# A change to a kernel

A Trainium2 kernel in raw Bass. Each change is traced through the code before it is run; then its result is given, and at the end why.

## The inputs

From the reference program:

~~~python
D_MODEL = 2048
BATCH = 1
SEQ = 512
DEPTH = 1
DEC_BATCH = 8
DEC_SEQ = 1
PAST_LEN = 1024
PAGE_SIZE = 128
MIX_WIDTH = D_MODEL
HEAD_DIM = 128
SB_HEADS = (MIX_WIDTH // 2) // HEAD_DIM
CM_DIM = 128
CM_HEADS = (MIX_WIDTH - SB_HEADS * HEAD_DIM) // CM_DIM
SB_W = SB_HEADS * HEAD_DIM
CM_W = CM_HEADS * CM_DIM
IN_W = 3 * SB_W + 2 * CM_W
CHUNK = 128
Q_BLOCK = 128
D_FF = ((8 * D_MODEL // 3 + 255) // 256) * 256
PLE_DIM = 256
EPS = 1e-6
SB_SCALE = 1.0 / math.sqrt(HEAD_DIM)
SB_BIAS_MIN = 2.0
SB_BIAS_MAX = 8.0
kernel_name = "hymba_stickbreak_chunkmlp_decode_step"
_drawn_inputs = setup_inputs
def setup_inputs(seed: int = 0) -> dict:
    key = jax.random.key(seed)
    ks = jax.random.split(key, 32)
    n_pages = PAST_LEN // PAGE_SIZE
    n_used = DEC_BATCH * n_pages
    n_phys = n_used + max(1, n_used // 4)
    def nrm(k, shape, s):
        return jax.random.normal(k, shape, jnp.float32) * s
    def gain(k, shape):
        return 1.0 + 0.1 * jax.random.normal(k, shape, jnp.float32)
    page_table = jax.random.permutation(ks[4], n_phys)[:n_used].reshape(DEC_BATCH, n_pages).astype(jnp.int32)
    sb_bias = (-jnp.linspace(SB_BIAS_MIN, SB_BIAS_MAX, SB_HEADS, dtype=jnp.float32)[None, :]
               + nrm(ks[25], (DEPTH, SB_HEADS), 0.1))
    return {
        "x_prompt": nrm(ks[0], (BATCH, SEQ, D_MODEL), 1.0),
        "x_sample": nrm(ks[1], (DEC_BATCH, DEC_SEQ, D_MODEL), 1.0),
        "cache_k": nrm(ks[2], (DEPTH, n_phys, PAGE_SIZE, SB_HEADS, HEAD_DIM), 1.0),
        "cache_v": nrm(ks[3], (DEPTH, n_phys, PAGE_SIZE, SB_HEADS, HEAD_DIM), 1.0),
        "page_table": page_table,
        "p_prompt": nrm(ks[5], (DEPTH, BATCH, SEQ, PLE_DIM), 1.0),
        "p_sample": nrm(ks[6], (DEPTH, DEC_BATCH, DEC_SEQ, PLE_DIM), 1.0),
        "g_mix": gain(ks[7], (DEPTH, D_MODEL)),
        "w_in": nrm(ks[8], (DEPTH, D_MODEL, IN_W), D_MODEL ** -0.5),
        "g_q": gain(ks[9], (DEPTH, HEAD_DIM)),
        "g_k": gain(ks[10], (DEPTH, HEAD_DIM)),
        "sb_bias": sb_bias,
        "sgu_ln_g": gain(ks[11], (DEPTH, CM_HEADS, CM_DIM)),
        "sgu_ln_b": nrm(ks[12], (DEPTH, CM_HEADS, CM_DIM), 0.02),
        "w_s": nrm(ks[13], (DEPTH, CM_HEADS, CHUNK, CHUNK), CHUNK ** -0.5),
        "b_s": gain(ks[14], (DEPTH, CM_HEADS, CHUNK)),
        "g_out_sb": gain(ks[15], (DEPTH, SB_W)),
        "g_out_cm": gain(ks[16], (DEPTH, CM_W)),
        "w_out": nrm(ks[17], (DEPTH, MIX_WIDTH, D_MODEL), MIX_WIDTH ** -0.5),
        "g_ffn": gain(ks[18], (DEPTH, D_MODEL)),
        "w_gate": nrm(ks[19], (DEPTH, D_MODEL, D_FF), D_MODEL ** -0.5),
        "w_up": nrm(ks[20], (DEPTH, D_MODEL, D_FF), D_MODEL ** -0.5),
        "w_down": nrm(ks[21], (DEPTH, D_FF, D_MODEL), D_FF ** -0.5),
        "g_ple": gain(ks[22], (DEPTH, D_MODEL)),
        "w_ple_gate": nrm(ks[23], (DEPTH, D_MODEL, D_MODEL), D_MODEL ** -0.5),
        "w_ple_proj": nrm(ks[24], (DEPTH, PLE_DIM, D_MODEL), PLE_DIM ** -0.5),
    }
def setup_inputs(seed=0):
    import zlib
    import numpy as np
    out = dict(_drawn_inputs(seed))
    spreads = {}
    factors = {'sgu_ln_b': 2.908, 'g_ple': 4.359}
    for name, (base, spread) in spreads.items():
        noise = np.random.default_rng([zlib.crc32(name.encode()), seed]).standard_normal(out[name].shape)
        drawn = base * np.exp(spread * noise) if base else spread * noise
        out[name] = __import__('jax').numpy.asarray(drawn.astype(out[name].dtype))
    for name, factor in factors.items():
        out[name] = (out[name] * factor).astype(out[name].dtype)
    return out
~~~

## The kernel

This version passes the check below. Parts that the changes do not touch are left out, as marked.

~~~python
from collections import defaultdict, deque, namedtuple
from contextlib import ExitStack
import concourse.bass as bass
from concourse import mybir
F32 = mybir.dt.float32
F32R = mybir.dt.float32r
I32 = mybir.dt.int32
ALU = mybir.AluOpType
ACT = mybir.ActivationFunctionType
AXIS = mybir.AxisListType
P = 128
D_MODEL = 2048
PROMPT = 512
SAMPLES = 8
TOK = PROMPT + SAMPLES
HALF = TOK // 2
HEADS = 8
PAGES = 8
# ... lines 19 to 21 left out
SCALE = float(P) ** -0.5
KT = D_MODEL // P
# ... lines 24 to 26 left out
U_MLP = HEADS
U_KV = U_MLP + 2 * HEADS
U_OUT = U_KV + 2 * HEADS
U_OUT_SB = U_OUT + 8
# ... lines 31 to 48 left out
DOWN_COPIES = 5
PROJ_JOBS = 4
UNIT_JOBS = 7
DOWN_JOBS = 4 * UNIT_JOBS
CHUNK_COPIES = 4 * DOWN_COPIES
# ... lines 54 to 105 left out
def plan():
    items, end, sums, pairs = [], KT, 0, 0
    for c in range(FFN_CHUNKS):
        unit = U_LOOP + CHUNK_UNITS * (c - 1) if c else U_FFN
        for i, (a, b) in enumerate(((0, 2), (1, 3), (4, 6), (5, 7))):
            items.append(add_pair(pairs, end, sums, c, unit + a, unit + b))
            pairs, end, sums = pairs + 1, end + UNIT_JOBS, sums + 4
            if c and i == 0:
                items.append(add_down(c - 1, end, sums, unit + 8))
                end, sums = end + DOWN_JOBS, sums + 16
# ... lines 116 to 126 left out
def tiles_before(u):
    if u <= U_OUT:
        return u
    if u <= U_FFN:
        return T_OUT + 2 * (u - U_OUT)
    return T_FFN + u - U_FFN
X_PIECES = [0, 2, 4, 6, 8, 12, 16]
X_SQUARES = KT
FIRST_COLS = 2 * P
K_PER = (3, 2)
# ... lines 137 to 144 stand in the diff
K_MOST = 4
def k_period(j):
# ... lines 147 to 160 stand in the diff
def k_pages(period):
    return [j for j in range(N_PAGES) if k_period(j) == period]
K_SLOT = [j % 3 if j < K_WIDE else j % 2 for j in range(N_PAGES)]
def k_turn(j):
    return K_SLOT[:j].count(K_SLOT[j])
# ... lines 166 to 169 left out
def build(nc, w_units, x_t, p_t, cache_k, cache_v, page_table, g_mix, g_out, g_ffn, g_ple, g_q, g_k,
# ... lines 171 to 175 left out
    with ExitStack() as ctx:
        def sb(name, shape, dt=F32, where=ctx):
            return where.enter_context(nc.sbuf_tensor(name, shape, dt))
        def sem(name):
            return ctx.enter_context(nc.semaphore(name))
# ... lines 181 to 197 left out
        with ExitStack() as early:
# ... lines 199 to 201 left out
            acc = sb("acc", [P, HEADS * P], where=early)
            v_ring = sb("v_ring", [P, RING, HEADS * P], where=early)
# ... lines 204 to 218 left out
        with ExitStack() as early:
            q = sb("q", [P, HEADS, TOK], where=early)
            o_cm = sb("o_cm", [P, HEADS, TOK], where=early)
# ... lines 222 to 231 left out
        ones = sb("ones", [P, P])
# ... lines 233 to 238 left out
        with ExitStack() as mixer:
# ... lines 240 to 254 left out
            a_s = sb("a_s", [P, 3, PAGES * HEADS], where=mixer)
# ... lines 256 to 281 left out
        out_ps = ctx.enter_context(nc.psum_tensor("out_ps", [P, 4, 512], F32))
        pair_ps = ctx.enter_context(nc.psum_tensor("pair_ps", [P, 2, 512], F32))
        tok_mix = ctx.enter_context(nc.psum_tensor("tok_mix", [P, 2, 512], F32))
        tok_ps, mix_ps = tok_mix[:, 0, :], tok_mix[:, 1, :]
        def tile_ps(t):
            return out_ps[:, 2 * (t % 2):2 * (t % 2) + 2, 0:HALF]
# ... lines 288 to 296 stand in the diff
            return w_raw[:, slot // 2, slot % 2 * 2 * SUB:(slot % 2 + 1) * 2 * SUB]
        def raw(i):
            return raw_slot(LOADS[i].slot)
# ... lines 300 to 325 left out
        DOWN_BANKS = (bank_x, bank_z, bank_v, bank_x, bank_z, bank_y, bank_v)
# ... lines 327 to 334 left out
        w_in_first = sem("w_in_first")
        w_in_half = sem("w_in_half")
        gain_in = sem("gain_in")
# ... lines 338 to 344 stand in the diff
        p_in = sem("p_in")
        proj_out = [sem(f"proj_out{i}") for i in range(STAGES)]
        h_kept = [sem(f"h_kept{i}") for i in range(STAGES)]
# ... lines 348 to 356 left out
        x_hi_done = sem("x_hi_done")
# ... lines 358 to 366 left out
        a_s_done = sem("a_s_done")
# ... lines 368 to 380 left out
        x_lo_done = sem("x_lo_done")
# ... lines 382 to 409 left out
        x_r_ready = sem("x_r_ready")
        first_hi_done = sem("first_hi_done")
        first_lo_done = sem("first_lo_done")
# ... lines 413 to 418 stand in the diff
        sb_sum_done = sem("sb_sum_done")
        out_done = sem("out_done")
        ended = sem("ended")
# ... lines 422 to 444 left out
        def _(sp):
# ... lines 446 to 453 left out
            def load_q_rows(b):
                if b:
                    sp.wait_ge(k_used, PAGES * b)
# ... lines 457 to 489 left out
            for u in range(U_FFN):
                if u < U_FFN - 1:
                    load_unit(u + 3)
                if u == K_PERIOD - 1:
                    sp.wait_ge(pair_read, 1)
                    sp.dma_start(q_rows_dram, acc[0:SAMPLES, :]).then_inc(q_rows_out, 16)
# ... lines 496 to 500 left out
                if U_KV + 2 <= u <= U_OUT and u % 2 == 0:
                    i = (u - U_KV - 2) // 2
                    sp.wait_ge(norm_done, 2 * HEADS + i + 1)
                    sp.dma_start(k_t[i], k_head[:, :]).then_inc(k_out, 16)
                    sp.wait_ge(out_read, U_KV + 2 * i + 2)
                    sp.dma_start(v_t[i], y[:, 1, :]).then_inc(v_out, 16)
                if u == U_KV + 2:
                    sp.wait_ge(cm_done, HEADS)
                    sp.dma_start(chunk_v_t, chunk_v[:, :, :]).then_inc(chunk_out, 16)
# ... lines 510 to 517 stand in the diff
                    sp.wait_ge(sb_sum_done, 1)
                    sp.dma_start(h[:, H_PAGES:KT, :], x_t[:, H_PAGES:KT, :]).then_inc(h_in[2], 16)
                if u == U_OUT_SB:
                    sp.dma_start(p_raw[:, :, :], p_t).then_inc(p_in, 16)
                if u > U_OUT_SB:
                    for k in range(2 * (u - U_OUT_SB - 1), 2 * (u - U_OUT_SB)):
# ... lines 524 to 528 left out
            def load(i):
# ... lines 530 to 534 left out
                else:
                    sp.wait_ge(out_done, value)
# ... lines 537 to 579 left out
        def _(pool):
            steps = [0]
            def chained(ins):
                steps[0] += 1
                ins.then_inc(pool_step, 1)
                pool.wait_ge(pool_step, steps[0])
            pool.memset(ones[:, :], 1.0).then_inc(ones_built, 1)
# ... lines 587 to 592 left out
            chained(pool.affine_select(out=causal[:, :], in_=ones[:, :], compare_op=ALU.is_gt, fill=0.0,
                                       base=0, pattern=[[1, P]], channel_multiplier=-1))
            chained(pool.affine_select(out=ident[:, :], in_=ones[:, :], compare_op=ALU.is_equal,
                                       fill=0.0, base=0, pattern=[[-1, P]], channel_multiplier=1))
            pool.memset(one[:, :], 1.0).then_inc(built, 1)
            pool.wait_ge(consts_in, CONSTS * 16)
            pool.affine_select(out=w_mix[:, :, :], in_=w_mix[:, :, :], compare_op=ALU.is_ge, fill=0.0,
                               base=0, pattern=[[0, HEADS], [1, P]], channel_multiplier=-1)\
# ... lines 601 to 613 stand in the diff
                if done is pool_step:
                    chained(ins)
# ... lines 616 to 624 stand in the diff
            for j in range(V_SLOTS):
                load_v(j)
            for _, kind, i in sorted(jobs):
                if kind == "load":
                    load_v(i)
                elif kind == "mlp":
                    pool.wait_ge(cm_done, i + 1)
                    add_squares(o_cm[:, i, :], cm_r, slice(0, TOK), cm_sum_done if i == HEADS - 1 else pool_step)
                else:
                    pool.wait_ge(tok_read, reads_before("av", U_KV + 3 + 2 * i) + 1)
                    add_squares(q[:, i, 0:PROMPT], sb_r, slice(0, PROMPT))
            pool.wait_ge(v_read, len(V_UNITS))
# ... lines 637 to 639 left out
            def sum_squares(n, k, square):
                pool.wait_ge(sq_done, X_SQUARES + 3 * HEADS + n * KT + k + 1)
                if k:
                    ins = pool.tensor_tensor(h_sum[:, :], h_sum[:, :], square, ALU.add)
                else:
                    ins = pool.tensor_copy(h_sum[:, :], square)
                ins.then_inc(h_sum_done, 1)
# ... lines 647 to 655 left out
            for n in range(FFN_CHUNKS - 1):
                extra = ALU.add if n else ALU.bypass
                for u in range(4):
# ... lines 659 to 661 left out
                    sums, copies = 8 * n + 2 * u, CHUNK_COPIES * n + DOWN_COPIES * u
                    pool.wait_ge(sums_staged, sums + 1)
                    send(0, residual(u, 0, 0))
                    pool.wait_ge(sums_staged, sums + 2)
# ... lines 666 to 677 left out
            for i in range(DOWN_STAGES):
                pool.wait_ge(h_added[i], 16 * (FFN_CHUNKS - 1) * DOWN_SLOT.count(i))
            for row, half in ((1, 1), (0, 1), (1, 0)):
                pool.dma_start(quarter(row, half), sums_of(q_dram), accum_op=ALU.add).then_inc(merged, 16)
# ... lines 682 to 684 left out
        def _(act):
# ... lines 686 to 688 left out
            def chained(ins):
                steps[0] += 1
                ins.then_inc(act_step, 1)
                act.wait_ge(act_step, steps[0])
            def high_w(u, j):
                cols = slice(j * 8 * P, (j + 1) * 8 * P)
                act.activation(w_hi[:, u % 2, cols], w_raw[:, u % 2, cols], ACT.Copy).then_inc(hi_done, 1)
            def split_w(u):
                act.wait_ge(w_in[u % 2], 16 * (u // 2 + 1))
                if u >= 2:
                    act.wait_ge(out_done, tiles_before(u - 1))
                for j in range(2):
                    high_w(u, j)
            def split(dst, src, gain):
                act.activation(dst, src, ACT.Copy, scale=gain).then_inc(x_hi_done, 1)
# ... lines 704 to 709 left out
            def rstd(n):
# ... lines 711 to 714 left out
                act.activation(sq[:, :], sq[:, :], ACT.Exp, scale=-0.5).then_inc(rstd_done, 1)
# ... lines 716 to 719 left out
            def logits(i):
# ... lines 721 to 723 left out
                chained(act.activation(z[:, 0:1024], pair_flat, ACT.Identity, bias=bias[:, i:i + 1],
                                       scale=SCALE))
                act.activation(z[:, 1024:CELLS], mix_ps[:, 0:CELLS - 1024], ACT.Identity,
                               bias=bias[:, i:i + 1], scale=SCALE).then_inc(z_done, 1)
            def take_turned(u):
                act.wait_ge(turned, turns.index(u) + 1)
                act.activation(v_tok[:, :, :].rearrange("p c n -> p (c n)"), tok_ps[:, :], ACT.Copy)\
                    .then_inc(tok_read, 1)
            def take_attention(i):
                act.wait_ge(av_ready, i + 1)
                act.activation(q[:, i, 0:PROMPT], tok_ps[:, :], ACT.Copy).then_inc(tok_read, 1)
            def soften(jobs):
                for l, zz, _ in jobs:
                    chained(act.activation(l, zz, ACT.Abs))
                for l, _, _ in jobs:
                    chained(act.activation(l, l, ACT.Exp, scale=-1.0))
                for l, _, done in jobs:
                    act.activation(l, l, ACT.Ln, bias=one[:, 0:1]).then_inc(done, 1)
            def weights_of_sample(u):
                if u - 1 in SUM_END:
                    b = SUM_END.index(u - 1)
                    act.wait_ge(arg_s_done, b + 1)
# ... lines 746 to 751 stand in the diff
                act.wait_ge(z_s_done, SUM_END.index(u) + 1)
                return [(soft_s[:, :], z_s[:, :], soft_s_done)]
            def square_residual(k):
                act.wait_ge(h_final, k + 1)
                act.activation(f[:, k, :], h[:, k, :], ACT.Square).then_inc(sq_done, 1)
            def weigh_residual(k):
# ... lines 758 to 761 left out
                act.activation(f[:, k, :], h[:, k, :], ACT.Copy, scale=gain_ffn[:, k:k + 1]).then_inc(f_done, 1)
            load_ln_exp()
            act.wait_ge(gain_in, 16)
            for k in range(KT):
                if k in X_PIECES:
                    act.wait_ge(x_in[X_PIECES.index(k)], 16)
# ... lines 768 to 788 left out
            act.activation(x_r[:, :], x_r[:, :], ACT.Exp, scale=-0.5).then_inc(x_r_ready, 1)
            for u in range(1, U_FFN):
# ... lines 791 to 824 left out
                elif u < U_OUT and u % 2 == 1:
# ... lines 826 to 830 left out
                        act.wait_ge(arg_done, i)
                        act.activation(z[:, :], z[:, :], ACT.Exp).then_inc(a_done, 1)
                        weights_of_sample(u)
# ... lines 834 to 839 stand in the diff
                    i = (u - U_KV - 2) // 2
                    if u == U_OUT:
                        act.wait_ge(out_done, U_OUT)
                        for k in range(HEADS):
                            split(x_hi[:, HEADS + k, :], o_cm[:, k, :], gain_out[:, HEADS + k:HEADS + k + 1])
# ... lines 845 to 853 left out
                elif u == U_OUT + 2:
                    split_w(u + 1)
                    act.wait_ge(arg_done, HEADS)
                    act.activation(z[:, :], z[:, :], ACT.Exp).then_inc(a_done, 1)
                else:
# ... lines 859 to 864 stand in the diff
                        if k >= 2:
                            weigh_residual(k - 2)
                if u == U_OUT_SB + 2:
                    act.wait_ge(p_in, 16)
                    act.wait_ge(v_out, 16 * HEADS)
                    for k in range(2):
                        act.activation(p_hi[:, k, :], p_raw[:, k, :], ACT.Copy).then_inc(p_hi_done, 1)
                if u == CM_ROOT:
                    root(1, HEADS * P, cm_r[:, :])
                    load_ln_exp()
# ... lines 875 to 880 stand in the diff
            def take_proj(n):
                act.wait_ge(ended, n + 1)
                if n >= STAGES:
                    act.wait_ge(proj_out[n % STAGES], 16 * (n // STAGES))
                act.activation(halves(proj_stage[:, n % STAGES, :]), tile_ps(n), ACT.Copy).then_inc(proj_taken, 1)
            def high_op(i, g, src, built_at):
                act.wait_ge(op_built, built_at + g + 1)
                act.activation(ops[i][0][:, 4 * g:4 * g + 4, :], src, ACT.Copy).then_inc(op_hi_done, 1)
            def after_end(end):
                act.wait_ge(ended, end)
            def high(job, dst, src):
                act.wait_ge(ended, FREED[job])
                act.activation(dst, src, ACT.Copy).then_inc(hi_done, 1)
            def high_pair(item, k):
# ... lines 895 to 899 left out
                else:
                    act.wait_ge(w_summed, item.sums + {1: 1, 2: 3, 4: 2, 5: 4}[k])
                    high(job, slot(w_hi, job), raw(item.loads + 1) if k == 4 else w_sum[:, :])
            def high_down(item, k):
# ... lines 904 to 911 left out
                elif i == 2:
                    act.wait_ge(w_summed, item.sums + 4 * u + 2)
                    high(job, as_blocks(slot(w_hi, job)), blocks_of(h0 + 1, 0))
                else:
                    act.wait_ge(w_summed, item.sums + 4 * u + {1: 1, 3: 3, 4: 4}[i])
# ... lines 917 to 923 left out
            def copy_part(n, acc):
                act.activation(part[:, n, :], acc, ACT.Copy).then_inc(copied, 1)
            def pair_of_tiles(item, acc, begun=False):
# ... lines 927 to 929 left out
                if not begun:
# ... lines 931 to 934 left out
                    if up and item.n % 4 == 1 and item.downs:
                        for i in range(STAGES, DOWN_STAGES):
                            act.wait_ge(h_added[i], 16 * item.downs * DOWN_SLOT.count(i))
# ... lines 938 to 940 left out
                    if building:
                        c = (v - 1) % 2
                        act.wait_ge(act_built, 4 * (v - 1) + 2)
                        act.activation(t13[0][:, :, c, :], halves(yg[:, 0, :]), ACT.Copy).then_inc(act_hi_done, 1)
# ... lines 945 to 948 left out
                    if building:
                        act.wait_ge(act_built, 4 * (v - 1) + 4)
                        act.activation(t24[0][:, :, c, :], yg[:, :, 0:HALF], ACT.Copy).then_inc(act_hi_done, 1)
# ... lines 952 to 963 left out
                if up:
                    act.wait_ge(up_done, v + 1)
                    c = v % 2
                    if v < BUILT_UPS:
                        act.activation(b11[0][:, c, :], yg[:, 0, 0:HALF], ACT.Copy).then_inc(act_hi_done, 1)
# ... lines 969 to 1070 left out
            act.activation(h_r[:, :], h_r[:, :], ACT.Exp, scale=-0.5).then_inc(root_done, 1)
# ... lines 1072 to 1078 left out
        def _(dve):
            count = {}
            def chained(ins, done=vec_step):
                count[done.name] = count.get(done.name, 0) + 1
                ins.then_inc(done, 1)
                dve.wait_ge(done, count[done.name])
# ... lines 1085 to 1090 left out
            def low_x(slot, src, gain):
                n_split[0] += 1
                dve.wait_ge(x_hi_done, n_split[0])
                dve.scalar_tensor_tensor(out=x_lo[:, slot, :], in0=src, scalar=gain, in1=x_hi[:, slot, :],
                                         op0=ALU.mult, op1=ALU.subtract).then_inc(x_lo_done, 1)
# ... lines 1096 to 1102 left out
            def take(t, dst, r):
                dve.wait_ge(out_done, t + 1)
                chained(dve.tensor_tensor(halves(dst), tile_ps(t), halves(r), ALU.mult), out_read)
            def score_page(j):
                b, pg = divmod(j, PAGES)
# ... lines 1108 to 1114 left out
                if pg == PAGES - 1:
                    dve.wait_ge(k_used, j + 1)
                    if b:
                        dve.wait_ge(a_s_done, b)
# ... lines 1119 to 1123 left out
            def keep_sample(b):
                dve.wait_ge(soft_s_done, b + 1)
                chained(dve.scalar_tensor_tensor(out=keep_s[:, :], in0=z_s[:, :], scalar=0.0,
                                                 in1=soft_s[:, :], op0=ALU.max, op1=ALU.add))
                chained(dve.scalar_tensor_tensor(out=z_s[:, :], in0=z_s[:, :], scalar=0.0,
                                                 in1=soft_s[:, :], op0=ALU.min, op1=ALU.subtract))
                def page(x, pg):
                    return x[:, pg * HEADS:(pg + 1) * HEADS]
                chained(dve.tensor_copy(page(soft_s, PAGES - 2), page(keep_s, PAGES - 1)))
                for pg in range(PAGES - 3, -1, -1):
# ... lines 1134 to 1149 stand in the diff
                chained(dve.tensor_tensor(z_s[:, :], z_s[:, :], tok_ps[:, 0:PAGES * HEADS], ALU.subtract),
                        tok_read)
                chained(dve.tensor_copy(dot_pad[:, :], z_s[:, 0:1]), arg_s_done)
            def diagonal(x):
                return x[:, 0:PROMPT].rearrange("p (c n) -> p c n", c=4)
            causal4 = causal[:, :].unsqueeze(1).to_broadcast([P, 4, P])
# ... lines 1156 to 1174 left out
            def out_tile(n, r):
                m = n % KT
                if n in (0, H_KEYS, H_PAGES):
                    dve.wait_ge(h_in[(0, H_KEYS, H_PAGES).index(n)], 16)
# ... lines 1179 to 1204 left out
            for u in range(1, U_FFN):
                t = u - 1
                pages = waiting + k_pages(u)
                later_pages = [j for j in pages[1:] if j % PAGES == 0]
                n_now = min(pages.index(later_pages[0]) if later_pages else len(pages), K_MOST)
                pages, waiting = pages[:n_now], pages[n_now:]
# ... lines 1211 to 1214 left out
                if u <= U_OUT:
                    if t > U_KV and t % 2 == 1 and t > U_KV + 2:
                        dve.wait_ge(v_out, 16 * ((t - U_KV - 1) // 2))
# ... lines 1218 to 1260 left out
                elif u <= U_OUT and u % 2 == 0:
                    i = (u - U_KV - 2) // 2
                    if u == U_OUT:
                        for k in range(HEADS):
                            low_x(HEADS + k, o_cm[:, k, :], gain_out[:, HEADS + k:HEADS + k + 1])
                    low_w(u + 1, 0)
# ... lines 1267 to 1272 stand in the diff
                else:
                    if u > U_OUT:
                        low_w(u + 1, 0)
                        low_w(u + 1, 1)
                    if u == U_OUT + 1:
                        keep_head(HEADS - 1)
                if u == U_OUT + 2:
                    exponents(HEADS - 1)
                    mask_weights(HEADS - 1)
                if U_KV < u < U_OUT and u % 2 == 1:
# ... lines 1283 to 1286 left out
                    if i:
                        exponents(i - 1)
                        if u - 1 in SUM_END:
                            weigh_sample(SUM_END.index(u - 1))
                        score_next()
                        mask_weights(i - 1)
# ... lines 1293 to 1299 stand in the diff
                if u in SB_SPLITS:
                    for k in SB_SPLITS[u]:
                        low_x(k, q[:, k, :], gain_out[:, k:k + 1])
                if u in SUM_END and u <= U_KV:
# ... lines 1304 to 1309 stand in the diff
                        dve.tensor_tensor(p_lo[:, k, :], p_raw[:, k, :], p_hi[:, k, :], ALU.subtract)\
                            .then_inc(p_lo_done, 1)
                if u >= U_OUT:
                    out_tile(2 * (u - U_OUT), cm_r if u < U_OUT_SB else sb_r)
# ... lines 1314 to 1339 left out
            def down_sums(item, u, n):
                h0, total = item.loads + 2 * u, as_blocks(down_sum(u))
                if n == 0:
# ... lines 1343 to 1346 left out
                    dve.wait_ge(w_summed, item.sums + 4 * u + 1)
# ... lines 1348 to 1354 left out
            def begin(item, stage):
# ... lines 1356 to 1379 left out
                elif stage == 2:
                    low_pair(item, 1)
                    dve.wait_ge(w_summed, item.sums + 1)
# ... lines 1383 to 1391 left out
            def join(dst, x, w):
                dve.tensor_tensor(dst, x, w, ALU.add).then_inc(joined, 1)
# ... lines 1394 to 1576 left out
        def _(pe):
            def block_products(u, blk, t, hi, lo, first, last):
                cols = slice(blk * P, (blk + 1) * P)
                terms = ((w_hi, hi), (w_hi, lo), (w_lo, hi))
                for n, (w, x) in enumerate(terms):
                    for a in range(2):
                        mm = pe.matmul(out_ps[:, 2 * (t % 2) + a, 0:HALF], w[:, u % 2, cols],
# ... lines 1584 to 1609 left out
            def sum_features(x, ready, done, reader):
                pe.wait_ge(ready, done)
                wait_free(pair_free, reader)
                for a in range(2):
                    mm = pe.matmul(pair_ps[:, a, 0:HALF], ones[:, :], x[:, a * HALF:(a + 1) * HALF],
# ... lines 1615 to 1618 left out
            def turn(src, u, ready, done):
                pe.wait_ge(ready, done)
                pe.wait_ge(tok_read, reads_before("turn", u))
                for c in range(4):
                    mm = pe.transpose(tok_ps[:, c * P:(c + 1) * P], src[:, c * P:(c + 1) * P], ident[:, :])
                mm.then_inc(turned, 1)
            def mix(i):
# ... lines 1626 to 1628 left out
                for c in range(4):
                    mm = pe.matmul(mix_ps[:, c * P:(c + 1) * P], v_tok[:, c, :], w_mix[:, i, :],
                                   start=True, stop=True)
                mm.then_inc(mixed, 1)
            def scores(i):
# ... lines 1634 to 1636 left out
                for kb in range(4):
                    key = k_head[:, kb * P:(kb + 1) * P]
                    mm = pe.matmul(pair_flat[:, DIAG(kb)], key, q[:, i, kb * P:(kb + 1) * P],
                                   start=True, stop=True)
                for kb in range(3):
# ... lines 1642 to 1644 left out
                    mm = pe.matmul(dst, key, q[:, i, PROMPT - n:PROMPT], start=True, stop=True)
                mm.then_inc(z_ready, 1)
            def sum_later(i):
# ... lines 1648 to 1651 left out
                pe.matmul(pair_flat[:, 512:1024], later[:, :], keep[:, 512:1024], start=True, stop=False,
                          skip_group_check=True)
                for col, src in ((512, keep[:, DIAG(1)]), (640, soft[:, P:2 * P]),
                                 (768, soft[:, 2 * P:3 * P]), (896, keep[:, DIAG(3)])):
                    pe.matmul(pair_flat[:, col:col + P], ones[:, :], src, start=False, stop=col == 896,
                              skip_group_check=True)
                pe.matmul(mix_ps[:, 0:256], later[:, :], keep[:, 1024:CELLS], start=True, stop=False,
                          skip_group_check=True)
                pe.matmul(mix_ps[:, 0:P], ones[:, :], keep[:, DIAG(2)], start=False, stop=False,
                          skip_group_check=True)
                pe.matmul(mix_ps[:, P:2 * P], ones[:, :], soft[:, 0:P], start=False, stop=True,
                          skip_group_check=True).then_inc(later_ready, 1)
            def attend(i, u):
# ... lines 1665 to 1669 left out
                for kb in range(3):
                    n = (3 - kb) * P
                    mm = pe.matmul(tok_ps[:, PROMPT - n:PROMPT], v_tok[:, kb, :], z[:, OFF[kb]:OFF[kb] + n],
                                   start=False, stop=kb == 2, skip_group_check=True)
                mm.then_inc(av_ready, 1)
            def weigh_values(j, u):
                b, pg = divmod(j, PAGES)
# ... lines 1677 to 1691 stand in the diff
                n = (PAGES - 1) * HEADS
                pe.matmul(tok_ps[:, 0:PAGES * HEADS], later[:, :], keep_s[:, :], start=True, stop=False,
                          skip_group_check=True)
                pe.matmul(tok_ps[:, 0:n], ones[:, :], soft_s[:, 0:n], start=False, stop=True,
                          skip_group_check=True).then_inc(later_s_ready, 1)
            def in_operand(b):
                return x_hi[:, b, :], x_lo[:, b, :]
            unit(0, 1, in_operand, each=lambda b: pe.wait_ge(x_lo_done, b + 1))
            pe.wait_ge(built, 1)
            for u in range(1, U_FFN):
                between = {}
# ... lines 1703 to 1719 left out
                elif u <= U_OUT:
                    between[8] = lambda u=u: turn(y[:, 1, :], u, out_read, u)
                    if u == CM_ROOT:
                        between[10] = lambda: sum_features(cm_r, cm_sum_done, 1, (root_done, 2))\
                            .then_inc(x_sum_ready, 1)
                elif u == U_OUT + 2:
                    between[10] = lambda: attend(HEADS - 1, U_OUT + 1)
                elif u == SB_ROOT:
                    between[2] = lambda: sum_features(sb_r, sb_sum_done, 1, (root_done, 3))\
# ... lines 1729 to 1734 stand in the diff
                    unit(u, 1, in_operand, between=between)
                else:
                    slot0 = HEADS if u < U_OUT_SB else 0
                    n0 = KT if u < U_OUT_SB else KT + HEADS
                    unit(u, 2, lambda b: in_operand(slot0 + b % 8), between=between,
                         each=(lambda b: pe.wait_ge(x_lo_done, n0 + b % 8 + 1))
                         if u in (U_OUT, U_OUT_SB) else None)
                if u == 2:
                    sum_head(1)
                elif u == U_MLP:
                    pe.wait_ge(norm_done, HEADS)
                    wait_free(pair_free, (pair_read, 1))
                    for hd in range(HEADS):
                        mm = pe.transpose(pair_flat[0:SAMPLES, hd * P:(hd + 1) * P], q[:, hd, PROMPT:TOK],
                                          ident[:, :])
                    mm.then_inc(q_rows_ready, 1)
# ... lines 1751 to 1760 left out
            def plain_block(job, b, tile, hi, lo, first, last):
                cols = slice(b * P, (b + 1) * P)
                w_h, w_l = slot(w_hi, job)[:, cols], slot(w_lo, job)[:, cols]
                for n, (w, x) in enumerate(((w_h, hi), (w_h, lo), (w_l, hi))):
                    for a in range(2):
                        mm = pe.matmul(tile[:, a, :], w, x[:, a * HALF:(a + 1) * HALF],
                                       start=first and n == 0, stop=last and n == 2)
                if last:
                    mm.then_inc(ended, 1)
            def product(item, k, acc, fresh):
# ... lines 1771 to 1773 left out
                for g in range(GROUPS):
# ... lines 1775 to 1778 left out
                    for n, (w, x) in enumerate(((w_h, hi), (w_h, lo), (w_l, hi))):
                        mm = pe.matmul(acc, w, x[:, g, :], start=fresh and g == 0 and n == 0,
                                       stop=g == GROUPS - 1 and n == 2, skip_group_check=True)
                mm.then_inc(ended, 1)
# ... lines 1783 to 1812 left out
            def down_tiles(item):
                pair0 = 4 * (item.n + 1)
                pe.wait_ge(act_lo_done, lows_of_up(2 * (item.n + 1)))
                for k in range(DOWN_JOBS):
                    u, i = k // UNIT_JOBS, DOWN_ORDER[k % UNIT_JOBS]
                    job = item.jobs + k
                    sums, copies = 8 * item.n + 2 * u, CHUNK_COPIES * item.n + DOWN_COPIES * u
# ... lines 1820 to 1840 left out
                    for a in range(2):
                        for c in range(2):
# ... lines 1843 to 1845 left out
                            for n, (w, x) in enumerate(((w_h, hi), (w_h, lo), (w_l, hi))):
                                mm = pe.matmul(DOWN_BANKS[i][:, a, :], w, x, start=fresh and c == 0 and n == 0,
# ... lines 1848 to 1850 left out
            for n in range(KT):
# ... lines 1852 to 1860 left out
                if n == 1:
# ... lines 1862 to 1864 left out
                    for a in range(2):
                        half = slice(a * HALF, (a + 1) * HALF)
                        pe.matmul(pair_ps[:, a, 0:HALF], ones[:, :], h_sum[:, half], start=True, stop=False)
                        mm = pe.matmul(pair_ps[:, a, 0:HALF], ones[:, :], f[:, KT - 1, half], start=False, stop=True)
# ... lines 1869 to 1982 left out
~~~

## The check

Each version is built for the chip and then run in the instruction-level simulator with its race detector on. The run must end, and the outputs must be finite and agree with the reference within bounds. A version can fail by a data race, a semaphore race, a deadlock, NaN or inf, wrong values, a read of memory that it has not written, or a refusal by the build. The simulator fills memory that was never written with NaN and refuses most reads of bytes that still belong to an earlier tile. The race detector takes semaphore waits and drains, with what follows from them, as order. Queue order serves between TensorE's matmuls and transposes, except in the row-tile case below; on another engine it does not order a compute instruction's write after an earlier compute instruction's read, whatever the distance. It also counts as data races, when nothing orders them, two engines on one PSUM bank and 32-partition quadrant, reads included; two matmuls from different row tiles of one tiling mode into one bank and quadrant; and two Pool instructions in which different Q7 cores both read or both write the same 16 partitions, the cores being counted from each operand's start partition. A wait on an engine's compute instruction covers its earlier compute instructions. Most reads of SBUF or PSUM bytes last written under another tensor's name are refused, padding included.

## Change 1, to the kernel above

~~~diff
--- before.py
+++ after.py
@@ -137,8 +137,8 @@
 CONSTS = 11
 RING = 2
 CM_ROOT = U_OUT - 2
-SB_ROOT = U_OUT + 5
-SB_SPLITS = {U_OUT_SB - 3 + i: range(3 * i, min(3 * i + 3, HEADS)) for i in range(3)}
+SB_ROOT = U_OUT + 7
+SB_SPLITS = {U_OUT_SB - 2: range(0, 5), U_OUT_SB - 1: range(5, HEADS)}
 K_PERIOD = 10
 K_WIDE = K_PER[0] * (U_KV - K_PERIOD)
 N_PAGES = SAMPLES * PAGES
@@ -147,14 +147,31 @@
     return K_PERIOD + j // K_PER[0] if j < K_WIDE else U_KV + (j - K_WIDE) // K_PER[1]
 LAST_K = [k_period(PAGES * b + PAGES - 1) for b in range(SAMPLES)]
 SUM_END = [p + 1 + (p + 1) % 2 for p in LAST_K]
-V_FIRST = [16, 19, 22, 25, 28, 31, 34, 38]
+V_FIRST = [16, 19, 22, 25, 28, 31]
 V_SLOTS = 3
+O_SLOTS = 4
+BY_TENSOR = len(V_FIRST)
+N_TENSOR = BY_TENSOR * PAGES
+SIXTH, SEVENTH = N_TENSOR, N_TENSOR + PAGES
+WEIGH_UNIT = dict(zip(range(SIXTH, N_PAGES), (35, 35, 36, 36, 37, 37, 38, 38) + (39, 39, 41, 41, 42, 43, 43, 44)))
+ADD_UNIT = dict(zip(range(SIXTH, N_PAGES), (35, 35, 36, 36, 37, 37, 38, 38) + (40, 40, 42, 42, 43, 44, 44, 45)))
+V_REDUCE = {39: BY_TENSOR, 45: BY_TENSOR + 1}
+V_SLOT = [j % V_SLOTS for j in range(SIXTH + 1)] + [1 + n % 2 for n in range(PAGES - 1)] + [2, 1, 4, 5, 6, 4, 5, 6]
+V_TOTAL = {BY_TENSOR: V_SLOT[SIXTH], BY_TENSOR + 1: V_SLOTS}
 def v_unit(j):
+    return V_FIRST[j // PAGES] + j % PAGES // 3
+def v_pages(u):
+    return [j for j in range(N_TENSOR) if v_unit(j) == u]
+def v_freed(j):
+    return v_unit(j) if j < N_TENSOR else ADD_UNIT[j]
+def v_turn(j):
+    return V_SLOT[:j].count(V_SLOT[j])
+def v_before(j):
+    return max((i for i in range(j) if V_SLOT[i] == V_SLOT[j]), default=None)
+def added(j):
     b, pg = divmod(j, PAGES)
-    return V_FIRST[b] + pg // 3
-def v_pages(u):
-    return [j for j in range(SAMPLES * PAGES) if v_unit(j) == u]
-V_UNITS = [u for u in range(V_FIRST[0], V_FIRST[-1] + 3) if v_pages(u)]
+    return (PAGES - 1) * (b - BY_TENSOR) + pg
+V_UNITS = sorted([(u, b) for b in range(BY_TENSOR) for u in range(V_FIRST[b], V_FIRST[b] + 3)] + list(V_REDUCE.items()))
 DIAG = lambda kb: slice(kb * P, (kb + 1) * P)
 OFF = {0: 512, 1: 1024, 2: 896}
 CELLS = 1280
@@ -288,9 +305,15 @@
         def k_slot(j):
             return k_third[:, :] if K_SLOT[j] == 2 else k_ring[:, K_SLOT[j], :]
         def v_slot(j):
-            return acc[:, :] if j % V_SLOTS == RING else v_ring[:, j % V_SLOTS, :]
-        def o_s_ps(u):
-            return out_ps[:, 2 * ((tiles_before(u + 1) - 1) % 2) + 1, HALF:HALF + HEADS]
+            return v_place(V_SLOT[j])
+        def v_place(i):
+            if i >= V_SLOTS:
+                first = (i - V_SLOTS) * HEADS * P
+                return o_cm[:, :, :].rearrange("p h n -> p (h n)")[:, first:first + HEADS * P]
+            return acc[:, :] if i == RING else v_ring[:, i, :]
+        def o_s_ps(u, b):
+            first = HALF + HEADS * (b % 2)
+            return out_ps[:, 2 * ((tiles_before(u + 1) - 1) % 2) + 1, first:first + HEADS]
         def raw_slot(slot):
             if slot == RAW_SLOTS - 1:
                 return w_fifth[:, :]
@@ -338,7 +361,7 @@
         consts_in = sem("consts_in")
         table_in = sem("table_in")
         k_in = [sem(f"k_in{i}") for i in range(3)]
-        v_in = [sem(f"v_in{i}") for i in range(V_SLOTS)]
+        v_in = [sem(f"v_in{i}") for i in range(V_SLOTS + O_SLOTS)]
         q_rows_out = sem("q_rows_out")
         q_rows_in = sem("q_rows_in")
         h_in = [sem(f"h_in{i}") for i in range(3)]
@@ -413,6 +436,10 @@
         ones_built = sem("ones_built")
         pool_step = sem("pool_step")
         v_used = sem("v_used")
+        v_weighed = sem("v_weighed")
+        v_added = sem("v_added")
+        total_used = sem("total_used")
+        v_scaled = sem("v_scaled")
         v_read = sem("v_read")
         h_sum_done = sem("h_sum_done")
         cm_sum_done = sem("cm_sum_done")
@@ -510,8 +537,10 @@
                 if u == LAST_K[-1] + 3:
                     sp.wait_ge(z_s_done, SAMPLES)
                     sp.dma_start(h[:, 0:H_KEYS, :], x_t[:, 0:H_KEYS, :]).then_inc(h_in[0], 16)
-                if u == V_UNITS[-1] + 2:
-                    sp.wait_ge(v_used, N_PAGES)
+                if u == U_OUT:
+                    sp.wait_ge(v_used, N_TENSOR)
+                    sp.wait_ge(total_used, 1)
+                    sp.wait_ge(v_added, added(SEVENTH + 1))
                     sp.dma_start(h[:, H_KEYS:H_PAGES, :], x_t[:, H_KEYS:H_PAGES, :]).then_inc(h_in[1], 16)
                 if u == U_OUT + 4:
                     sp.wait_ge(av_ready, HEADS)
@@ -601,13 +630,18 @@
                 .then_inc(built, 1)
             def load_v(j):
                 page = pool.value_load(table[0:1, j:j + 1], min_val=0, max_val=N_PHYS - 1)
-                if j >= V_SLOTS:
-                    pool.wait_ge(v_used, j - V_SLOTS + 1)
-                elif j % V_SLOTS == RING:
+                before = v_before(j)
+                if before is None and V_SLOT[j] >= V_SLOTS:
+                    pool.wait_ge(x_lo_done, KT + HEADS)
+                elif before is not None and before < N_TENSOR:
+                    pool.wait_ge(v_used, before + 1)
+                elif before is not None:
+                    pool.wait_ge(v_added, added(before))
+                elif V_SLOT[j] == RING:
                     pool.wait_ge(q_rows_out, 16)
                 pool.dma_start(v_slot(j),
                                cache_v[bass.ds(page, 1), :, :].rearrange("a p n -> (a p) n"))\
-                    .then_inc(v_in[j % V_SLOTS], 16)
+                    .then_inc(v_in[V_SLOT[j]], 16)
             def add_squares(x, total, cols, done=pool_step):
                 chained(pool.tensor_tensor(pool_sq[:, cols], x, x, ALU.mult))
                 ins = pool.tensor_tensor(total[:, cols], total[:, cols], pool_sq[:, cols], ALU.add)
@@ -616,9 +650,11 @@
                 else:
                     ins.then_inc(done, 1)
                     pool.wait_ge(done, 1)
-            jobs = [(v_unit(j - V_SLOTS) + 0.8, "load", j) for j in range(V_SLOTS, N_PAGES)]
+            freed = [U_OUT - 0.3 if v_before(j) is None else v_freed(v_before(j)) for j in range(V_SLOTS, N_PAGES)]
+            jobs = [(freed[j - V_SLOTS] + 0.8, "load", j) for j in range(V_SLOTS, N_PAGES)]
             jobs += [(U_MLP + 3.5 + 2 * i, "mlp", i) for i in range(HEADS)]
-            jobs += [(U_KV + 3.7 + 2 * i, "attention", i) for i in range(HEADS)]
+            jobs += [(U_KV + 3.7 + 2 * i, "attention", i) for i in range(HEADS - 1)]
+            jobs += [(U_OUT + 3.9, "attention", HEADS - 1)]
             pool.wait_ge(table_in, 16)
             pool.wait_ge(x_lo_done, KT)
             pool.wait_ge(sq_done, X_SQUARES)
@@ -746,6 +782,19 @@
                     if b >= 3:
                         act.wait_ge(v_used, PAGES * (b - 2))
                     act.activation(a_s[:, b % 3, :], z_s[:, :], ACT.Exp).then_inc(a_s_done, 1)
+            def weigh_page(j):
+                b, pg = divmod(j, PAGES)
+                act.wait_ge(a_s_done, b + 1)
+                act.wait_ge(v_in[V_SLOT[j]], 16 * (v_turn(j) + 1))
+                for hd in range(HEADS):
+                    values = v_slot(j)[:, hd * P:(hd + 1) * P]
+                    at = pg * HEADS + hd
+                    ins = act.activation(values, values, ACT.Copy, scale=a_s[:, b % 3, at:at + 1])
+                ins.then_inc(v_scaled, 1)
+            def weigh_pages(u):
+                for j in range(SEVENTH, N_PAGES):
+                    if WEIGH_UNIT[j] == u:
+                        weigh_page(j)
             def sample_job(u):
                 if u not in SUM_END:
                     return []
@@ -834,6 +883,7 @@
                     rstd(2 * HEADS + i)
                     if not i:
                         weights_of_sample(u)
+                    weigh_pages(u)
                     if i:
                         take_attention(i - 1)
                 elif u <= U_OUT:
@@ -859,6 +909,8 @@
                     split_w(u + 1)
                 if u == U_OUT + 3:
                     take_attention(HEADS - 1)
+                if u > U_OUT:
+                    weigh_pages(u)
                 if u > U_OUT_SB:
                     for k in range(2 * (u - U_OUT_SB - 1), 2 * (u - U_OUT_SB)):
                         square_residual(k)
@@ -875,6 +927,8 @@
                 if u == SB_ROOT:
                     root(2, HEADS * P, sb_r[:, :])
                     load_ln_exp()
+                if u == min(SB_SPLITS):
+                    act.wait_ge(v_read, len(V_UNITS))
                 if u in SB_SPLITS:
                     for k in SB_SPLITS[u]:
                         split(x_hi[:, k, :], q[:, k, :], gain_out[:, k:k + 1])
@@ -1134,16 +1188,37 @@
                     chained(dve.tensor_tensor(page(soft_s, pg), page(soft_s, pg + 1), page(keep_s, pg + 1),
                                               ALU.add), keep_s_done if pg == 0 else vec_step)
             def take_values(u):
-                if u not in V_UNITS:
-                    return
-                b = v_pages(u)[0] // PAGES
-                dve.wait_ge(out_done, tiles_before(u + 1))
-                sums = q[:, :, PROMPT + b]
-                if u == V_FIRST[b]:
-                    dve.tensor_copy(sums, o_s_ps(u)).then_inc(v_read, 1)
-                else:
-                    dve.wait_ge(v_read, V_UNITS.index(u))
-                    dve.tensor_tensor(sums, sums, o_s_ps(u), ALU.add).then_inc(v_read, 1)
+                for n, (v_u, b) in enumerate(V_UNITS):
+                    if v_u == u:
+                        dve.wait_ge(out_done, tiles_before(u + 1))
+                        sums = q[:, :, PROMPT + b]
+                        if b >= BY_TENSOR or u == V_FIRST[b]:
+                            dve.tensor_copy(sums, o_s_ps(u, b)).then_inc(v_read, 1)
+                        else:
+                            dve.wait_ge(v_read, n)
+                            dve.tensor_tensor(sums, sums, o_s_ps(u, b), ALU.add).then_inc(v_read, 1)
+            def weigh_page(j):
+                b, pg = divmod(j, PAGES)
+                dve.wait_ge(v_in[V_SLOT[j]], 16 * (v_turn(j) + 1))
+                values = v_slot(j).rearrange("p (h d) -> p h d", h=HEADS)
+                weights = a_s[:, b % 3, pg * HEADS:(pg + 1) * HEADS].unsqueeze(2).to_broadcast([P, HEADS, P])
+                if pg == 0:
+                    dve.wait_ge(a_s_done, b + 1)
+                chained(dve.tensor_tensor(values, values, weights, ALU.mult), v_weighed)
+            def add_page(j):
+                b, pg = divmod(j, PAGES)
+                if b > BY_TENSOR:
+                    dve.wait_ge(v_scaled, pg + 1)
+                if j == SEVENTH + 1:
+                    dve.wait_ge(x_lo_done, KT + HEADS)
+                total = v_place(V_TOTAL[b])
+                chained(dve.tensor_tensor(total, v_slot(j - 1) if pg == 1 else total, v_slot(j), ALU.add), v_added)
+            def pages_of(u):
+                for j in range(SIXTH, N_PAGES):
+                    if j < SEVENTH and WEIGH_UNIT[j] == u:
+                        weigh_page(j)
+                    if ADD_UNIT[j] == u and j % PAGES:
+                        add_page(j)
             def weigh_sample(b):
                 dve.wait_ge(later_s_ready, b + 1)
                 count[tok_read.name] = reads_before("later", SUM_END[b])
@@ -1267,6 +1342,7 @@
                     low_w(u + 1, 1)
                     score_next()
                     if u < U_OUT:
+                        pages_of(u)
                         keep_head(i)
                     if u in SUM_END:
                         keep_sample(SUM_END.index(u))
@@ -1293,7 +1369,7 @@
                     if i:
                         dve.wait_ge(k_out, 16 * i)
                     normalise(2 * HEADS + i, k_head[:, :], y[:, t % 2, :], gain_k[:, 0:1])
-                if u == CM_ROOT:
+                if u == CM_ROOT + 1:
                     invert(1, cm_r[:, :])
                 if u == SB_ROOT:
                     invert(2, sb_r[:, :])
@@ -1304,6 +1380,8 @@
                     keep_sample(SUM_END.index(u))
                 while pages:
                     score_next()
+                if u % 2 or u >= U_OUT:
+                    pages_of(u)
                 if u == U_OUT_SB + 2:
                     for k in range(2):
                         dve.wait_ge(p_hi_done, k + 1)
@@ -1677,15 +1755,24 @@
                 pages = v_pages(u)
                 if pg == 0:
                     pe.wait_ge(a_s_done, b + 1)
-                pe.wait_ge(v_in[j % V_SLOTS], 16 * (j // V_SLOTS + 1))
-                if j == pages[0] and V_UNITS.index(u) > 1:
-                    pe.wait_ge(v_read, V_UNITS.index(u) - 1)
+                pe.wait_ge(v_in[V_SLOT[j]], 16 * (v_turn(j) + 1))
+                n = V_UNITS.index((u, b))
+                if j == pages[0] and n > 1:
+                    pe.wait_ge(v_read, n - 1)
                 for hd in range(HEADS):
                     at = pg * HEADS + hd
-                    mm = pe.matmul(o_s_ps(u)[:, hd:hd + 1], v_slot(j)[:, hd * P:(hd + 1) * P],
+                    mm = pe.matmul(o_s_ps(u, b)[:, hd:hd + 1], v_slot(j)[:, hd * P:(hd + 1) * P],
                                    a_s[:, b % 3, at:at + 1], start=False, stop=j == pages[-1],
                                    skip_group_check=True)
                 mm.then_inc(v_used, 1)
+            def sum_total(u, b):
+                pe.wait_ge(v_added, added(PAGES * b + PAGES - 1))
+                pe.wait_ge(v_read, V_UNITS.index((u, b)))
+                total = v_place(V_TOTAL[b])
+                for hd in range(HEADS):
+                    mm = pe.matmul(o_s_ps(u, b)[:, hd:hd + 1], total[:, hd * P:(hd + 1) * P], ones[:, 0:1],
+                                   start=False, stop=True, skip_group_check=True)
+                mm.then_inc(total_used, 1)
             def sum_later_sample(b, u):
                 pe.wait_ge(keep_s_done, b + 1)
                 pe.wait_ge(tok_read, reads_before("later", u))
@@ -1729,6 +1816,8 @@
                         .then_inc(x_sum_ready, 1)
                 for at, j in zip((14, 11, 7), reversed(v_pages(u))):
                     between[at] = lambda j=j, u=u: weigh_values(j, u)
+                if u in V_REDUCE:
+                    between[14] = lambda u=u: sum_total(u, V_REDUCE[u])
                 if u - 1 in SUM_END:
                     between[4] = lambda u=u: sum_later_sample(SUM_END.index(u - 1), u - 1)
                 if u < U_OUT:
~~~

### Trace

1. Hunks in order.
- Constants: `SB_ROOT` 45→47. `SB_SPLITS` becomes 46: heads 0-4, 47: heads 5-7. `V_FIRST` keeps six samples; schedule tables for pages 48-63 are new.
- `v_slot`/`v_place`: slots 3-6 lie in `o_cm`. `o_s_ps` alternates 8 columns by `b % 2`.
- Semaphores: `v_in` has 7; new are `v_weighed`, `v_added`, `total_used`, `v_scaled`.
- SP: the `h[:, H_KEYS:H_PAGES, :]` load moves to u=40 with three waits.
- Pool: `load_v` waits by `v_before`; job keys change; attention 7 moves to 43.9.
- ACT: `weigh_page` for sample 7, a `v_read` wait at u=46.
- DVE: `take_values` rewritten; `weigh_page`, `add_page`, `pages_of`; `invert(1)` moves to 39.
- PE: `weigh_values` re-indexed, `sum_total` at units 39 and 45.

2. Tables by hand. `LAST_K` = 12, 15, 17, 20, 23, 26, 30, 34, so `SUM_END` = 14, 16, 18, 22, 24, 28, 32, 36. ACT makes `a_s` at 15, 17, 19, 23, 25, 29, 33, 37, before units 16, 19, 22, 25, 28, 31 and the weighing from 35 and 39. `V_SLOT[48:]` = 0; 1,2,1,2,1,2,1; 2,1,4,5,6,4,5,6. The list has 64 entries. Slots 3-6 take 4·1024 = 4096 of the 8·520 = 4160 floats of `o_cm`: in bounds.

3. Are the `a_s` slots safe now that `v_used` stops at 48? b=6 writes slot 0 after `v_used` ≥ 32 (sample 3 ended), b=7 writes slot 1 after `v_used` ≥ 40 (sample 4 ended). No later write comes. Both values are reachable with 48 PE pages.

4. Pool loads. Page 48: before=45, waits `v_used` 46. Page 49: before=46. Page 51: before=49, waits `v_added` 1. Page 56: before=54, value 6; 57: before=55, value 7. Page 61: before=58, 7+2=9; 63: before=60, value 11. `add_page` increments once for pg 1..7, so the counts match. A reload waits for the add, which follows the weighing of the same page. The `v_in` value, `16 * (v_turn(j) + 1)`, for page 56 is 16·(16+3+1)=320, matching 20 loads of slot 2.

5. Is there a cycle for sample 6? DVE u=35 weighs 48 and 49 and adds 49. Page 51 is loaded at 35.8, after attention 4 (35.7), which needs ACT's `take_attention(4)` at u=35. That needs `mask_weights(4)`, done earlier in DVE u=35 than its closing `pages_of`. DVE u=36 then waits for 51 without blocking that chain. Pages 52, 53 come at 36.8 for u=37. Pages 54, 55 come at 37.8, behind attention 5, which depends on DVE u=37 before its `pages_of`. The add of 55 in u=38 gives `v_added` 7. PE unit 39 waits for 7 and `v_read` 18, the index of (39, 6) after eighteen ordinary entries. The chain runs forward.

6. Sample 7. Pool loads 56, 57 at 38.8, before attention 6 at 39.7; ACT scales them in u=39 before `take_attention(6)`. That is the order Pool uses, so no cycle. DVE u=40 adds 57 after `v_scaled` 2. Pages 58-60 go out at 40.5, are scaled at 41, 41, 42, and added at 42, 42, 43. Pages 61, 62 at 42.8 wait for 9 and 10 (DVE 42); 63 at 43.8 waits for 11 (DVE 43); these precede attention 7 at 43.9. Adds 44, 44, 45 give 14, awaited by PE unit 45. Placing attention 7 last avoids nothing being loaded behind ACT u=43: ACT u=43 takes attention first, then scales 61, 62, already requested. Closed.

7. Does anything still read `o_cm` when it is reused? Readers of the finished heads are ACT `split`, DVE `low_x` and Pool `add_squares`. `pool.wait_ge(x_lo_done, KT + HEADS)` is 24, reached by the eighth `low_x` at u=40, itself after `x_hi_done`. Pool's squaring is `chained`, so its reads are finished before its own DMAs. For the DVE write of slot 3, `dve.wait_ge(x_lo_done, KT + HEADS)` covers DVE's own earlier reads, which queue order alone would not. Pool's reads reach DVE by `cm_sum_done`, PE `sum_features(cm_r...)`, ACT's root at 38 and `invert(1)` at 39, one period before the write; the waits inside `root` and `invert` are left out, but `cm_r` could not be correct without them.

8. Is the name right in those bytes? Slot 3 is written by DVE and 4-6 by DMA, all as `o_cm`, and read as `o_cm`. For `h` over the early pages, SP waits `v_used` 48, `total_used` 1 (slot 0 read by PE) and `v_added` 8 (slots 1, 2 read by the add of 57). Nothing after that uses slots 0-2: pages 58-63 use 4-6 and the total slot 3.

9. PSUM. At unit 39, tile 39 puts the output in bank 3, columns 260-267; at unit 45, second tile 51, bank 3, columns 268-275. Both fit 512. `between[14]` lies in the second half of a two-tile unit, after that tile's first `start=True` has cleared the bank's bits. The Trainium skill's PSUM page says a matmul without that flag overwrites where the bit is clear. Each column gets one matmul, so `start=False` gives the plain sum. `ones[:, 0:1]` sums over partitions; the products were weighted before, so the value equals the former sum. The operands are SBUF fp32, legal for TensorE.

10. Reading those columns: `dve.wait_ge(out_done, tiles_before(u + 1))`, then `v_read`. The call site of `take_values` is left out. Whether it precedes the take that frees the bank cannot be read; the old kernel already had a two-tile unit 40 on this path.

11. End of the mixer. `v_read` ends at 20. Pool makes `sb_sum_done` after it; SP waits for that at u=44, having already issued unit 47's weights, enough for PE 45 and DVE 46. ACT at 46 waits `v_read` 20 before `split`; DVE's `low_x` at 46 waits for ACT. If `take_values` for unit 45 stood behind `low_x`, this would lock. The printed tail through `low_x` and `pages_of` holds no such call before `out_tile`, so an early place or iteration 45's end is what remains plausible; that line is unseen.

12. Another late wait: `out_tile` at n = `H_PAGES` waits `h_in[2]`, which follows `sb_sum_done`. DVE reaches tile 10 in u=45, so `H_PAGES` must be about 11 or more. Its value is left out. No printed line shows a conflict.

13. Final readers of `q`: ACT's wait on `v_read` orders `split` after the sample sums; DVE's `low_x` follows by `x_hi_done`. `SB_ROOT` 47: PE's sum comes in unit 47, ACT's root and `invert(2)` in 47, first `sb_r` use at u=48. x_hi slots 0-7 are free since `out_done` 40, and `x_lo_done` totals 32 for unit 48.

14. Operand rules: ACT Copy with a `[P,1]` scale in place, and DVE products with a broadcast of `a_s`, all start at partition 0 in SBUF. Legal.

15. Forecast: the version should pass. The riskiest new access is DVE and DMA writing pages into `o_cm`, closed by the waits for `x_lo_done` at 24. The residual risk is a deadlock around the late `v_read` 20, through `H_PAGES` or the unseen call of `take_values`.

Verdict before the run: it passes the check (chance of passing: 79 in 100).

### Result

The version passed the check. It also gave the right result on a Trainium2 chip.

## Why change 1 passed

A near version failed with a data race:

~~~text
RaceCondition: Single-core race (core 0)
WRITE(o_cm) without proper synchronization with prior op READ(o_cm) which is DVE instruction #543, but this WRITE is only synchronized with DVE instructions through #542.
[cut]
~~~

From that version to this one:

~~~diff
--- before.py
+++ after.py
@@ -1210,4 +1210,6 @@
                 if b > BY_TENSOR:
                     dve.wait_ge(v_scaled, pg + 1)
+                if j == SEVENTH + 1:
+                    dve.wait_ge(x_lo_done, KT + HEADS)
                 total = v_place(V_TOTAL[b])
                 chained(dve.tensor_tensor(total, v_slot(j - 1) if pg == 1 else total, v_slot(j), ALU.add), v_added)
~~~

The riskiest place is the reuse of `o_cm` as page storage. `V_TOTAL` gives sample 7 slot `V_SLOTS`, which is 3, and `v_place(3)` is the first 1024 floats of each `o_cm` row: head 0 (520) and 504 floats of head 1. In period 40 DVE reads those heads in `low_x(HEADS + k, o_cm[:, k, :], ...)`. Later in the same period `pages_of` reaches `add_page(57)`, which writes slot 3.

Both ends are DVE instructions. The check's stated rule decides the case: outside TensorE, queue order does not order a compute instruction's write after an earlier compute instruction's read. `x_lo_done` gains 16 from the input splits and 8 here, so `dve.wait_ge(x_lo_done, KT + HEADS)` waits for 24, when all eight reads are complete.

The near version lacks only those two lines. Its message has a WRITE(o_cm) ordered through DVE #542 but not after the READ by #543. The writer is not named; it is likely `add_page(57)`, and #543 likely the `low_x` of head 0. The wait on `v_scaled` 2 did not order them.

Pool's first loads into slots 4 to 6 have their own `pool.wait_ge(x_lo_done, KT + HEADS)`, which both versions hold. This version was also right on the chip; the near version there: not run.

The trace in hindsight. The forecast was right. Step 7 decided it: it named the DVE write of slot 3, and the wait that covers DVE's own reads, "which queue order alone would not". The near version's message confirms that danger. The recounted values hold: `v_added` 1, 6, 7, 9, 10, 11 and 14; `v_in` 320; `v_read` 18, then 20; bank 3, columns 260-267 and 268-275. Steps 10 and 11 left the call place of `take_values` open, and step 12 guessed at the value of `H_PAGES`; step 7 also leaned on unseen waits inside `root` and `invert`. The pass settles that none of these gives a deadlock or a reported race; it does not show the left-out lines themselves.

To carry over. When a change has a compute instruction put new data into a buffer that earlier compute instructions of the same non-TensorE engine read shortly before, look for a wait that covers those reads up to the last of them, such as one on a semaphore that they increment, or for an explicit drain; under this check queue order does not serve.
